# A change to a kernel

A Trainium2 kernel in raw Bass. Each change is traced through the code before it is run; then its result is given, and at the end why.

## The inputs

From the reference program:

~~~python
D_MODEL = 1024
BATCH = 1
SEQ = 512
DEPTH = 2
CHUNK = 64
REC_CHUNK = 16
Q_BLOCK = 128
N_MEM = 256
EPS = 1e-6
MASK_VALUE = -1e30
LB_FLOOR = 1e-30
MLA_HEADS = 4
MLA_Q_LORA = 256
MLA_KV_LORA = 256
MLA_NOPE = 128
MLA_ROPE = 64
MLA_V = 128
MLA_QK = MLA_NOPE + MLA_ROPE
ROPE_THETA = 10000.0
GLA_HEADS = 4
GLA_DK = 32
GLA_DV = 64
GLA_GATE_RANK = 16
GLA_TAU = 16.0
HGRN_HEADS = 4
HGRN_DK = 64
HGRN_DV = 64
D_MIX = MLA_HEADS * MLA_V + GLA_HEADS * GLA_DV + HGRN_HEADS * HGRN_DV
IN_SIZES = (
    MLA_Q_LORA, MLA_KV_LORA, MLA_ROPE,
    GLA_HEADS * GLA_DK, GLA_HEADS * GLA_DK, GLA_HEADS * GLA_DV,
    GLA_GATE_RANK, GLA_HEADS * GLA_DV,
    HGRN_HEADS * HGRN_DK, HGRN_HEADS * HGRN_DK,
    HGRN_HEADS * HGRN_DV, HGRN_HEADS * HGRN_DV,
)
P_IN = sum(IN_SIZES)
CA_HEADS = 4
CA_HEAD_DIM = 128
D_FF = 2816
CONV_WIDTH = 3
kernel_name = 'hybrid_mla_gla_hgrn2_memory_convglu'
~~~

The reference program's inputs, by name, type and shape:

~~~text
x: float32 [1, 512, 1024]
mem: float32 [1, 256, 1024]
positions: int32 [1, 512]
norm_mix: float32 [2, 1024]
w_in: float32 [2, 1024, 2384]
mla_q_lat_norm: float32 [2, 256]
w_q_up: float32 [2, 256, 768]
mla_kv_lat_norm: float32 [2, 256]
w_kv_up: float32 [2, 256, 1024]
mla_q_norm: float32 [2, 192]
mla_k_norm: float32 [2, 192]
gla_w_gate: float32 [2, 16, 128]
gla_b_gate: float32 [2, 128]
gla_out_norm: float32 [2, 64]
hgrn_lb_logits: float32 [2, 256]
hgrn_out_norm: float32 [2, 64]
w_mix_out: float32 [2, 1024, 1024]
norm_ca: float32 [2, 1024]
norm_mem: float32 [2, 1024]
w_ca_q: float32 [2, 1024, 512]
w_ca_kv: float32 [2, 1024, 1024]
ca_q_norm: float32 [2, 128]
ca_k_norm: float32 [2, 128]
w_ca_out: float32 [2, 512, 1024]
norm_ffn: float32 [2, 1024]
w_ffn_in: float32 [2, 1024, 5632]
ffn_conv_w: float32 [2, 3, 2816]
ffn_conv_b: float32 [2, 2816]
w_ffn_out: float32 [2, 2816, 1024]
~~~

## The kernel

This version passes the check below. Parts that the changes do not touch are left out, as marked.

~~~python
def build_trunk(nc, A, out):
    import concourse.bass as bass
    from concourse import mybir
    from contextlib import ExitStack
    import math
    import numpy as np
    f32, f32r, bf16 = mybir.dt.float32, mybir.dt.float32r, mybir.dt.bfloat16
    i32, u8 = mybir.dt.int32, mybir.dt.uint8
    ACT, ALU, AX = mybir.ActivationFunctionType, mybir.AluOpType, mybir.AxisListType
    P = 128
    DEPTH, D, P_IN = A["w_in"].shape
    SEQ = A["x"].shape[1]
    NM = A["mem"].shape[1]
    NT, KD, MT = SEQ // P, D // P, NM // P
    QL, KVL = A["w_q_up"].shape[1], A["w_kv_up"].shape[1]
    NH = 4
    NOPE = VD = P
    QK = A["w_q_up"].shape[2] // NH
    ROPE = QK - NOPE
    GDK, GDV = A["gla_w_gate"].shape[2] // NH, A["gla_out_norm"].shape[1]
    RANK = A["gla_w_gate"].shape[1]
# ... lines 22 to 24 left out
    FC = DFF // P
# ... lines 26 to 40 left out
    ROPE_LR = ROPE + RANK
    rows_of, at = {}, 0
# ... lines 43 to 45 left out
        rows_of[name] = (at, n)
        at += n
    ROWS = at
# ... lines 49 to 54 left out
    slabs, slab_at = [], {}
    def slab(name, nk, cols, src):
        slab_at[name] = len(slabs)
# ... lines 58 to 107 left out
    def half_of(name, w, nk_all, half, k0=0):
        for n in range((nk_all + 1) // 2):
            nk = min(2, nk_all - 2 * n)
            slab((name, half, n), nk, HALF, cut(w, k0 + 2 * n, nk, half * HALF, HALF))
    for half in range(2):
# ... lines 113 to 127 left out
    for half in range(2):
# ... lines 129 to 133 left out
        for half in range(2):
            half_of(("ffo", g), A["w_ffn_out"], FCG, half, k0=g * FCG)
    NS = len(slabs)
    RAW, SPLIT, SLAB = 3, 3, 1024
    with ExitStack() as ctx:
        def sb(name, shape, dt=f32):
            return ctx.enter_context(nc.sbuf_tensor(name, shape, dt))
# ... lines 141 to 144 left out
        ident = sb("ident", [P, P])
        ones = sb("ones", [P, P])
        pair_eye = sb("pair_eye", [P, P])
        LEVELS = (2, 4, 8, 16, 32, 64)
# ... lines 149 to 156 left out
        gains_all = sb("gains_all", [P, DEPTH, ROWS + 1])
        nope_gains = sb("nope_gains", [P, 2, DEPTH])
# ... lines 159 to 165 stand in the diff
        base = nc.sbuf_base - ARENA
        def place(name, kb, shape, dt=f32):
            size = 4 * int(np.prod(shape[1:]))
            assert int(kb * KB) + size <= ARENA, name
            return nc.alloc_sbuf_tensor_at(name, shape, dt, offset=base + int(kb * KB))
        x_hi = place("x_hi", 0, [P, KD, SEQ], f32r)
        x_lo = place("x_lo", 16, [P, KD, SEQ], f32r)
        R0, R1, R2, R3, R4, R5, R6 = 32, 48, 72, 80, 104, 125, 141
# ... lines 174 to 176 left out
        gate_tmp = place("gate_tmp", R6 + 14, [P, SEQ])
# ... lines 178 to 184 left out
        lat = place("lat", R1, [P, 4, SEQ])
# ... lines 186 to 190 left out
        q_tok, k_tok = place("q_tok", R3, [P, NT, NH * QK]), place("k_tok", R3 + 12, [P, NT, NH * QK])
        q_sq = place("q_sq", R1, [P, NT, NH * QK])
        k_sq = place("k_sq", R0 + 8, [P, NT, NH * NOPE])
        ya_hi, ya_lo = place("ya_hi", R3 + 4, [P, NH, SEQ], f32r), place("ya_lo", R3 + 12, [P, NH, SEQ], f32r)
        yb_hi, yb_lo = place("yb_hi", R1 + 8, [P, NH, SEQ], f32r), place("yb_lo", R1 + 16, [P, NH, SEQ], f32r)
        Qx = [[place(f"Qx{x}_{i}", kb, [P, NH, SEQ]) for i, kb in enumerate((16 * x, 16 * x + 8))] for x in range(2)]
        qk = place("qk", R3 + 12, [P, 3, SEQ])
        decay_x = place("decay_x", R3 + 20, [P, 3, SEQ // 2])
        o_tok = place("o_tok", R1, [P, NT, 512])
        k_hat = place("k_hat", R1 + 8, [P, 3, NT, P])
        state = place("state", R1 + 14, [P, NT - 1, 512])
        o_sq = place("o_sq", R1 + 20, [P, 2, 512])
        Q, K = place("Q", R4, [P, 3, SEQ]), place("K", R4 + 6, [P, 3, SEQ])
        decay = place("decay", R4 + 12, [P, 3, SEQ])
        decay_m = place("decay_m", R4 + 18, [P, 3, SEQ // 2])
        rope_lr = place("rope_lr", R4 + 18, [ROPE_LR, SEQ])
        bv_tok = place("bv_tok", R5, [P, NT, NH * GDV])
# ... lines 208 to 214 stand in the diff
        cq_tok = place("cq_tok", R3 + 8, [P, NT, NH * P])
        cqT = place("cqT", R3 + 16, [P, NH, SEQ])
# ... lines 217 to 223 left out
        conv_silu = [place(f"conv_silu{i}", 85 + 2 * i, [P, SEQ]) for i in range(2)]
# ... lines 225 to 231 stand in the diff
        pos_i = place("pos_i", R4 + 2, [P, NT], i32)
        pos_f = place("pos_f", R4 + 3, [P, NT])
        ang = place("ang", R4 + 4, [P, NT, ROPE // 2])
# ... lines 235 to 239 left out
        pb = [ctx.enter_context(nc.psum_tensor(f"bank{i}", [P, 512], f32)) for i in range(8)]
# ... lines 241 to 251 left out
        S = {n: ctx.enter_context(nc.semaphore(n)) for n in names}
# ... lines 253 to 255 left out
        def gain_of(layer, name, n):
            c = rows_of[name][0] + n
            return gains_all[:, layer, c:c + 1]
# ... lines 259 to 267 left out
            def link(ins):
                count[0] += 1
                ins.then_inc(sem, 1)
                eng.wait_ge(sem, count[0])
# ... lines 272 to 278 left out
        DIAG = 516
# ... lines 280 to 290 stand in the diff
            if m <= 2:
                return (decay if m == 1 else decay_m)[rows_, f, 0:n]
# ... lines 293 to 295 left out
        PER_LAYER = dict(
# ... lines 297 to 299 left out
            gate_mm=1, diag_mm=2, score_mm=20, probsT_mm=20, pv_mm=2 * NH, sweep_mm=4 * len(LEVELS), khat_t=3, u_mm=NT - 1,
# ... lines 301 to 303 left out
            diag_evac=2, score_exp=20, probsT_evac=20, pv_hi=2 * NH, qx_done=2 * len(LEVELS), khat_evac=3, o_sq_done=NT, o_evac=NT, o_r=NT,
# ... lines 305 to 308 left out
            o_done=NT, yT_lo=4, h_added=8 * NT, m_lo_done=KD, ck_ss=1, ck_done=1, cq_ss=NT, gate_ready=FC, act_ready=FC,
            a_lo_done=FC)
        def past(layer, name):
            return layer * PER_LAYER[name]
        with nc.Block() as block:
            arrivals, total = [], [0] * RAW
            @block.sync
            def _(sp):
                def x_tile(t):
                    sp.dma_start(x_tok[:, t, :], A["x"][0, t * P:(t + 1) * P, :]).then_inc(x_in[t], 16)
                def small_rows():
                    for name, (r0, n) in rows_of.items():
# ... lines 321 to 325 left out
                        sp.dma_start(rows[r0 - KD:r0 - KD + n, :, :], src).then_inc(S["rows_in"], 16)
# ... lines 327 to 331 left out
                for layer in range(DEPTH):
                    for i, (nk, cols, src) in enumerate(slabs):
# ... lines 334 to 339 left out
                        if i == slab_at["mix", 1, 0]:
# ... lines 341 to 344 left out
                            for m in range(MT):
                                sp.dma_start(mem_tok[:, m, :], A["mem"][0, m * P:(m + 1) * P, :]).then_inc(S["mem_in"], 16)
# ... lines 347 to 355 left out
                for half in range(2):
                    for t in range(NT):
                        sp.wait_ge(S["h_added"], DEPTH * PER_LAYER["h_added"] - NT * (2 - half) + t + 1)
# ... lines 359 to 374 left out
                pool.tensor_tensor(even[0], odd[1], even[2], ALU.mult).then_inc(S["pair_prod"], 1)
# ... lines 376 to 378 left out
            def score_base(pool, x):
                v = small[:, DIAG:DIAG + 16 * NT].rearrange("p (two n e) -> p n e two", two=2, n=NT)
                for n in range(NT):
                    pool.tensor_tensor((scores_g, scores_h)[x][:, n].rearrange("p h (c two) -> p h c two", two=2),
                                       pair_eye[:, :].rearrange("p (c two) -> p c two", two=2).unsqueeze(1).to_broadcast([P, NH, P // 2, 2]),
# ... lines 384 to 395 stand in the diff
# ... lines 396 to 474 left out
            released = {}
            freed, count = {}, {}
            @block.tensor
            def _(pe):
                def turn_rows(src, n):
                    for l in range(DEPTH):
                        mm = pe.transpose(pb[6][:, l * P:l * P + n], src[0:n, l, :], ident[0:n, 0:n])
                    mm.then_inc(S["rows_t"], 1)
# ... lines 483 to 487 left out
                for layer in range(DEPTH):
                    def mark(ins, sem):
                        ins.then_inc(sem, 1)
                        count[id(sem)] = count.get(id(sem), 0) + 1
                        return sem, count[id(sem)]
                    def claim(b):
                        if b in freed:
                            pe.wait_ge(*freed[b])
                    def use(name):
                        nk, cols, _ = slabs[slab_at[name]]
                        i = layer * NS + slab_at[name]
                        pe.wait_ge(S["lo_split"], i + 1)
                        return [w[i % SPLIT][:, 0:nk * cols].rearrange("p (k c) -> p k c", k=nk) for w in (w_hi, w_lo)]
                    def product(o, a, b, first, last):
                        (ah, al), (bh, bl) = a, b
                        pe.matmul(o, ah, bh, start=first, stop=False)
                        pe.matmul(o, ah, bl, start=False, stop=False)
                        return pe.matmul(o, al, bh, start=False, stop=last)
# ... lines 506 to 525 left out
                    def turn_x_first():
                        for t in range(NT):
                            turn_x(0, t, 7)
                        freed[7] = (S["h_in"], KD)
                    def spread_r(n):
                        claim(4)
                        if layer == 0 and n == 0:
                            pe.wait_ge(S["r_diag_done"], 1)
                            src = r_diag[:, :, :].rearrange("p t c -> p (t c)")
                        else:
                            pe.wait_ge(S["h_sq_sum"], past(layer, "h_sq_sum") + 2 * n)
                            src = h_sq[:, 0, :]
                        mark(pe.matmul(pb[4][:, :], ones[:, :], src, start=True, stop=True), S["r_mm"])
                        freed[4] = (S["r_bc_done"], past(layer, "r_bc_done") + n + 1)
                    def r_columns(n):
                        claim(6)
                        pe.wait_ge(S["h_sq_sum"], past(layer, "h_sq_sum") + n)
                        for t in range(NT):
                            mm = pe.matmul(pb[6][:, t:t + 1], h_sq[:, 0, t * P:(t + 1) * P], ones[:, 0:1], start=True, stop=True)
                        mark(mm, S["r_cols_mm"])
                        freed[6] = (S["r_done"], past(layer, "r_done") + n + 1)
# ... lines 547 to 555 left out
                    def feature_chunk(name, b, w, done, evac, cols=P):
                        claim(b)
                        wh, wl = use(name)
                        for k in range(KD):
                            pe.wait_ge(S["x_lo_done"], past(layer, "x_lo_done") + w * KD + k + 1)
                            mm = product(pb[b][0:cols, :], (wh[:, k, :], wl[:, k, :]), (x_hi[:, k, :], x_lo[:, k, :]),
# ... lines 562 to 567 stand in the diff
                        for i, n in enumerate(names):
                            if i in before:
                                before[i]()
                            wh, wl = use(n)
                            for kk in range(slabs[slab_at[n]][0]):
                                if ready is not None:
                                    pe.wait_ge(*ready(k))
# ... lines 575 to 588 left out
                    def attend(base, banks, groups, score, n_keys, q_from, values, pT, pr, steps=None, between=lambda i: None):
# ... lines 590 to 592 left out
                        for i in steps or range(items + pv_after(base)):
# ... lines 594 to 613 left out
                            if 0 <= j < items and j % n_groups == n_groups - 1:
# ... lines 615 to 623 left out
                                mark(mm, S["pv_mm"])
                                freed[b] = (S["pv_lo"], past(layer, "pv_lo") + base // MLA_ITEMS * NH + hd + 1)
# ... lines 626 to 646 stand in the diff
                    pe.wait_ge(S["lat_sq_sum"], past(layer, "lat_sq_sum") + 2)
# ... lines 648 to 654 left out
                    pe.wait_ge(S["rope_lr_done"], past(layer, "rope_lr_done") + 1)
# ... lines 656 to 664 left out
                    token_group([("kv_up", 1)], 4, NH * P, L, 2, None, S["v_mm"], (S["v_evac"], past(layer, "v_evac") + 0))
# ... lines 666 to 675 stand in the diff
                            pe.wait_ge(S["qk_done"], past(layer, "qk_done") + z * NT + t + 1)
                            b = 2 * (t % 2)
                            claim(b)
# ... lines 679 to 687 left out
                    def tok_unit(name, group, k, ts):
                        wh, wl = use((name, k // 2))
# ... lines 690 to 706 left out
                    def diagonals(pair):
                        claim(3)
                        if pair:
                            pe.wait_ge(S["pair_prod"], past(layer, "pair_prod") + 1)
                        else:
                            pe.wait_ge(S["qk_prod"], past(layer, "qk_prod") + 1)
                        for n in range(NT):
                            for f in range(3):
                                c, hs = (8 * n, slice(0, NH)) if f == 0 else (8 * n + NH + 2 * (f - 1), slice(NH, NH + 2))
                                mm = pe.matmul(pb[3][:, c:c + hs.stop - hs.start], qk[:, f, n * P:(n + 1) * P], head_of[:, hs],
                                               start=True, stop=True)
# ... lines 718 to 725 stand in the diff
                    pe.wait_ge(S["qkT_evac"], past(layer, "qkT_evac") + 4 * NT)
# ... lines 727 to 734 left out
                    def mix_units(where):
                        for u in range(mixed[0], mixed[0] + MIX_UNITS[where]):
                            k, c = u // NT, u % NT
                            wh, wl = use(("mix", 0, k // 2))
                            if k == 0:
                                claim(4 + c)
                            if c == 0:
                                pe.wait_ge(S["pv_lo"], past(layer, "pv_lo") + k + 1)
                            mm = product(pb[4 + c][:, :], (wh[:, k % 2, c * P:(c + 1) * P], wl[:, k % 2, c * P:(c + 1) * P]),
                                         (ya_hi[:, k, :], ya_lo[:, k, :]), k == 0, False)
                            if k % 2 and c == NT - 1:
                                released[layer * NS + slab_at["mix", 0, k // 2]] = mark(mm, S["slab_used"])
                        mixed[0] += MIX_UNITS[where]
# ... lines 748 to 787 left out
                    for n in range(NT):
# ... lines 789 to 804 left out
                                           start=(n == 0 and hh == 0), stop=(hh == 2 * NH - 1), skip_group_check=True)
# ... lines 806 to 834 stand in the diff
                    memory_half(0)
                    token_group([("caq", n) for n in range(KD // 2)], 0, NH * P, X, 0, lambda k: (S["x_lo_done"], past(layer, "x_lo_done") + KD + k + 1),
                                S["cq_mm"], (S["cq_evac"], past(layer, "cq_evac") + 0), before={2: lambda: r_columns(1)})
# ... lines 838 to 868 left out
                    project("cao", NH, lambda k: (S["pv_lo"], past(layer, "pv_lo") + NH + k + 1), X, H_ADDS, 0, k0=NH)
                    project("cao", NH, None, X, H_ADDS, 1, k0=NH)
                    for g in range(FG):
# ... lines 872 to 881 stand in the diff
                            project(("ffo", g), FCG, lambda k: (S["a_lo_done"], past(layer, "a_lo_done") + g * FCG + k + 1), (a_hi, a_lo),
                                    (2 + g) * H_ADDS, half, turned=layer < DEPTH - 1)
            @block.scalar
            def _(act_):
# ... lines 886 to 895 left out
                def gains_in(r0, r1, n):
                    act_.wait_ge(S["rows_t"], n)
                    act_.activation(gains_all[:, :, r0:r1], pb[6][:, 0:DEPTH * P].rearrange("p (l r) -> p l r", l=DEPTH)[:, :, 0:r1 - r0],
                                    ACT.Copy).then_inc(S["gains_ready"], 1)
                    act_.wait_ge(S["gains_ready"], n)
                gains_in(0, KD, 1)
                act_.wait_ge(S["constants_made"], 1)
                for layer in range(DEPTH):
                    def split_through(i):
                        while nsplit[0] <= min(i, DEPTH * NS - 1):
                            k = nsplit[0]
                            n = slabs[k % NS][0] * slabs[k % NS][1]
                            act_.wait_ge(raw_in[k % RAW], arrivals[k])
                            if k >= SPLIT:
                                act_.wait_ge(*released[k - SPLIT])
                            act_.activation(w_hi[k % SPLIT][:, 0:n], raw[k % RAW][:, 0:n], ACT.Copy).then_inc(S["hi_split"], 1)
                            nsplit[0] += 1
                    def ahead(name):
                        split_through(layer * NS + slab_at[name] + SPLIT - 1)
                    def inverse_rms(dst, tmp, ss, n, done):
                        link(act_.activation(tmp, ss, ACT.Ln, bias=eps_c[:, 0:1], scale=1.0 / n))
                        act_.activation(dst, tmp, ACT.Exp, scale=-0.5).then_inc(done, 1)
                    LOG_EXP = "natural_log_exp_and_others"
                    def norm(w, name, ks):
                        for k in ks:
# ... lines 921 to 928 stand in the diff
                        act_.wait_ge(S["r_cols_mm"], past(layer, "r_cols_mm") + n)
                        inverse_rms(small[:, r_col + 8:r_col + 12], small[:, r_col + 4:r_col + 8], pb[6][:, 0:NT], D, S["r_done"])
# ... lines 931 to 933 left out
                    def attend(base, banks, groups, n_keys, scale, pT, pr, y, turns_first, between):
# ... lines 935 to 937 left out
                        def exponentials(i):
# ... lines 939 to 942 left out
                            for t in groups[i % n_groups]:
                                n, st = n_keys(t), ATT + base // MLA_ITEMS * NH * NT + hd * NT + t
                                ex = act_.activation(pr[i % FLIGHT][:, c:c + n], pb[score_banks[i % len(score_banks)]][:, c:c + n], ACT.Exp,
                                                     bias=small[:, st + 32:st + 33], scale=scale(hd, t),
# ... lines 947 to 949 left out
                        def turned(j):
# ... lines 951 to 980 left out
                    if layer == 0:
                        split_through(0)
                        for k in range(KD):
                            act_.wait_ge(S["hT_mm"], k + 1)
                            act_.activation(x_hi[:, k, :], pb[k][:, :], ACT.Copy, scale=gain_of(0, "norm_mix", k)).then_inc(S["x_hi_done"], 1)
                        split_through(1)
                        for k in range(1, KD):
                            act_.wait_ge(S["x_lo_done"], k + 1)
# ... lines 989 to 1001 left out
# ... lines 1002 to 1010 stand in the diff
                        act_.activation(lat_sq[:, n, :], lat[:, n, :], ACT.Square).then_inc(S["lat_sq_done"], 1)
                        g_ = gain_of(layer, "mla_q_lat_norm", n) if n < 2 else gain_of(layer, "mla_kv_lat_norm", n - 2)
                        act_.activation(lat_hi[:, n, :], lat[:, n, :], ACT.Copy, scale=g_).then_inc(S["lat_hi_done"], 1)
# ... lines 1014 to 1052 left out
                    for t in range(NT):
# ... lines 1054 to 1060 stand in the diff
                        act_.wait_ge(S["qk_ss"], past(layer, "qk_ss") + NT + t + 1)
                        inverse_rms(small[:, c + 128:c + 132], small[:, c + 96:c + 100], small[:, c + 64:c + 68], QK, S["qk_r"])
                    ahead(("bvr", 0))
                    act_.wait_ge(S["gate_min"], past(layer, "gate_min") + 1)
                    act_.activation(decay[:, 0, :], decay[:, 0, :], ACT.Exp, scale=1.0 / TAU).then_inc(S["gate_done"], 1)
                    def qkT(z, ts):
                        dn, dr = ((qT_n, qT_r), (kT_n, kT_r))[z]
                        for t in ts:
                            b = 2 * (t % 2)
                            act_.wait_ge(S["qkT_mm"], past(layer, "qkT_mm") + 2 * (z * NT + t) + 1)
                            act_.activation(dn[:, :, t * P:(t + 1) * P], pb[b][:, :].rearrange("p (h q) -> p h q", h=NH),
                                            ACT.Copy, scale=gain_of(layer, "mla_qk_nope", 0) if z else 1.0).then_inc(S["qkT_evac"], 1)
# ... lines 1073 to 1085 left out
                    act_.activation(decay[:, 1:3, :], decay[:, 1:3, :], ACT.Sigmoid).then_inc(S["f_sig"], 1)
# ... lines 1087 to 1097 left out
                        act_.activation(sg_tok[:, t, 0:256], pb[4 + t][:, 256:512], ACT.Silu, scale=r_mix(t)).then_inc(S["tok_evac"], 1)
# ... lines 1099 to 1106 stand in the diff
                        if i == 2:
                            ahead(("cig", 1))
# ... lines 1109 to 1140 left out
                    for f in range(3):
                        act_.wait_ge(S["khat_t"], past(layer, "khat_t") + f + 1)
                        act_.activation(k_hat[:, f], pb[f][:, :].rearrange("p (n q) -> p n q", n=NT), ACT.Copy).then_inc(S["khat_evac"], 1)
# ... lines 1144 to 1190 left out
                    for r in range(2):
                        act_.wait_ge(S["ckT_mm"], past(layer, "ckT_mm") + r + 1)
                        act_.activation(ckT[:, 2 * r:2 * r + 2, :], pb[2 + r][:, :].rearrange("p (h q) -> p h q", h=2), ACT.Copy,
                                        scale=gain_of(layer, "ca_k_norm", 0)).then_inc(S["ckT_evac"], 1)
                    ahead(("ckv", 1, 1))
                    for t in range(NT):
                        act_.wait_ge(S["cqT_mm"], past(layer, "cqT_mm") + t + 1)
                        act_.activation(cqT[:, :, t * P:(t + 1) * P], pb[4 + t][:, :].rearrange("p (h q) -> p h q", h=NH),
                                        ACT.Copy, scale=gain_of(layer, "ca_q_norm", 0)).then_inc(S["cqT_evac"], 1)
# ... lines 1200 to 1216 left out
                    for g in range(FG):
                        for c in range(FCG):
                            n = g * FCG + c
# ... lines 1220 to 1226 stand in the diff
                                    act_.activation(h_tok[:, i // 2, i % 2 * HALF:(i % 2 + 1) * HALF], pb[4 + i % 4][:, :], ACT.Copy
# ... lines 1228 to 1230 left out
                            act_.wait_ge(S["act_ready"], past(layer, "act_ready") + n + 1)
                            act_.activation(a_hi[:, c, :], act[n % 2][:, :], ACT.Copy).then_inc(S["a_hi_done"], 1)
                        if g == FG - 1 and layer + 1 < DEPTH:
                            act_.preload_act_table_set(LOG_EXP)
# ... lines 1235 to 1240 stand in the diff
            @block.vector
            def _(dve):
# ... lines 1243 to 1286 left out
                for layer in range(DEPTH):
# ... lines 1288 to 1345 left out
                    def add_to_h(base, half, between=lambda c: None):
                        if base == 0 and layer == 0:
                            dve.wait_ge(S["h_in"], KD)
                        for c in range(NT):
                            k = half * NT + c
                            dve.wait_ge(S["proj_mm"], past(layer, "proj_mm") + base + k + 1)
                            dve.tensor_tensor(h[:, k, :], h[:, k, :], pb[PROJ_BANKS[base // H_ADDS][half] + c][:, :], ALU.add).then_inc(S["h_added"], 1)
                            between(c)
# ... lines 1354 to 1396 left out
                        dve.tensor_tensor(lat[:, n, :], pb[n][:, :], r_bc[:, :], ALU.mult).then_inc(S["lat_evac"], 1)
# ... lines 1398 to 1415 left out
                    def query(t):
# ... lines 1417 to 1422 left out
                        rope = rope_of(q_tok, t)
# ... lines 1424 to 1429 left out
                    def shared_rope_key():
# ... lines 1431 to 1437 left out
                        dve.tensor_reduce(small[:, R_KR:R_KR + NT], sq, AX.X, ALU.add).then_inc(S["kr_done"], 1)
# ... lines 1439 to 1445 left out
                    def key(t):
                        nope, rope = nope_of(k_tok, t), rope_of(k_tok, t)
# ... lines 1448 to 1450 left out
                        dve.tensor_tensor(rope, kr_rot[:, t, :].unsqueeze(1).unsqueeze(1).to_broadcast([P, 2, 2, ROPE]),
                                          factor.to_broadcast([P, 2, 2, ROPE]), ALU.mult).then_inc(S["qk_done"], 1)
# ... lines 1453 to 1464 left out
                    for t in range(NT):
                        feature(t + 1)
                        key_squares(t)
# ... lines 1468 to 1474 stand in the diff
# ... lines 1475 to 1483 left out
                    def next_queries(x, m):
                        f = slice(1, 3) if x else slice(0, 1)
                        if m == 0:
                            ins = dve.tensor_tensor(Q[:, f, :], Q[:, f, :], decay[:, f, :], ALU.mult)
                        else:
                            q = odd_blocks(Q[:, f, :], m)
                            d = block_decay(m, slice(0, P), f).rearrange("p f (b two) -> p f b two", two=2)[:, :, :, 0:1]
                            ins = dve.tensor_tensor(q, q, d.to_broadcast([P, 1 + x, SEQ // (2 * m), m]), ALU.mult)
# ... lines 1492 to 1503 left out
                    for li, m in enumerate(LEVELS):
# ... lines 1505 to 1509 left out
                        for x, sc in enumerate((scores_g, scores_h)):
                            if li == 0:
                                dve.wait_ge(S["scores_base"], past(layer, "scores_base") + NT * (x + 1))
                            for two in range(2):
                                dve.wait_ge(S["sweep_mm"], past(layer, "sweep_mm") + 4 * li + 2 * x + two + 1)
                                bank = pb[2 * x + two][:, :].rearrange("p (f c m) -> p f c m", f=2 * NH, m=m)
                                pair = sc[:, 2 * two:2 * two + 2].rearrange("p n h q -> p (n h) q")
                                dve.copy_predicated(odd_blocks(pair, m), mask, bank).then_inc(S["swept"], 1)
                    dve.wait_ge(S["zeroed"], past(layer, "zeroed") + 5)
                    for n in range(NT - 1):
                        dve.wait_ge(S["u_mm"], past(layer, "u_mm") + n + 1)
                        for hh in range(2 * NH):
# ... lines 1522 to 1526 left out
                            else:
                                st = dve.scalar_tensor_tensor(state[r, n, c], state[r, n - 1, c], block_decay(P, r, f)[:, n:n + 1],
# ... lines 1529 to 1535 left out
                    def gated(n):
# ... lines 1537 to 1542 left out
                        dve.tensor_tensor(o_tok[:, n, :], o_tok[:, n, :], sg_tok[:, n, :], ALU.mult).then_inc(S["o_done"], 1)
# ... lines 1544 to 1548 left out
                    for c in range(4):
                        dve.wait_ge(S["yT_hi"], past(layer, "yT_hi") + c + 1)
# ... lines 1551 to 1561 stand in the diff
                    keys = ckv_tok[:, :, 0:HALF].rearrange("p m (h x) -> p m h x", h=NH)
                    key_r = small[:, R_CK + 16:R_CK + 24].rearrange("p (m h) -> p m h", m=MT).unsqueeze(3)
                    dve.wait_ge(S["ckv_evac"], past(layer, "ckv_evac") + MT)
# ... lines 1565 to 1568 left out
                    dve.tensor_tensor(keys, keys, key_r.to_broadcast([P, MT, NH, P]), ALU.mult).then_inc(S["ck_done"], 1)
# ... lines 1570 to 1584 left out
                    for g in range(FG):
                        for c in range(FCG):
# ... lines 1587 to 1590 left out
                            dve.wait_ge(S["ffn_mm"], past(layer, "ffn_mm") + 2 * n + 1)
                            dve.tensor_tensor(gi[:, CONV - 1:], pb[4 * g + 2 * (n % 2)][:, :], r_bc[:, :], ALU.mult).then_inc(S["gate_ready"], 1)
                            dve.wait_ge(S["gate_ready"], past(layer, "gate_ready") + n + 1)
# ... lines 1594 to 1601 left out
                            dve.tensor_tensor(act[n % 2][:, :], conv_silu[n % 2][:, :], up_s[n % 2][:, :], ALU.mult).then_inc(S["act_ready"], 1)
# ... lines 1603 to 1632 left out
~~~

## The check

Each version is built for the chip and then run in the instruction-level simulator with its race detector on. The run must end, and the outputs must be finite and agree with the reference within bounds. A version can fail by a data race, a semaphore race, a deadlock, NaN or inf, wrong values, a read of memory that it has not written, or a refusal by the build. The simulator fills memory that was never written with NaN and refuses most reads of bytes that still belong to an earlier tile.

## Change 1, to the kernel above

~~~diff
--- before.py
+++ after.py
@@ -159,7 +159,7 @@
         spread = sb("spread", [P, SPREAD])
         w_gate = sb("w_gate", [ROPE_LR, NH * GDK])
         r_bc = sb("r_bc", [P, SEQ])
-        small = sb("small", [P, 588])
+        small = sb("small", [P, 604])
         KB = 1024
         ARENA = 157 * KB
         arena = sb("arena", [P, ARENA // 4])
@@ -208,7 +208,7 @@
         ci_tok = place("ci_tok", R5 + 4, [P, NT, NH * HDV])
         sg_tok = place("sg_tok", R5 + 8, [P, NT, 512])
         mem_tok = place("mem_tok", R0, [P, MT, D])
-        m_hi, m_lo = place("m_hi", R1, [P, KD, NM], f32r), place("m_lo", R1 + 8, [P, KD, NM], f32r)
+        m_hi, m_lo = place("m_hi", R1, [P, KD, NM], f32r), place("m_lo", R5 + 4, [P, KD, NM], f32r)
         ckv_tok = place("ckv_tok", R2, [P, MT, D])
         ckv_sq = place("ckv_sq", R3, [P, MT, NH, P])
         ckT = place("ckT", R3 + 4, [P, NH, NM])
@@ -225,7 +225,7 @@
         up_s = [place(f"up_s{i}", 89 + 2 * i, [P, SEQ]) for i in range(2)]
         act = [place(f"act{i}", 93 + 2 * i, [P, SEQ]) for i in range(2)]
         mix_rows, rows = place("mix_rows", R4 + 17, [KD, DEPTH, P]), place("rows", R4 + 20, [P, DEPTH, P])
-        junk = place("junk", R5 + 8, [P, D], bf16)
+        junk = place("junk", R5 + 1, [P, D], bf16)
         junk_v = place("junk_v", R5 + 4, [P, NH, QK], bf16)
         lb_rows = place("lb_rows", R4 + 0, [DEPTH * 2, P])
         lb_t = place("lb_t", R4 + 1, [P, 8, 2, DEPTH])
@@ -280,11 +280,11 @@
         FLIGHT = 3
         def pv_after(base):
             return FLIGHT + (2 if base else 1)
-        PROJ_BANKS = ((4, 0), (0, 4), (4, 0), (0, 4))
+        PROJ_BANKS = ((4, 0), (4, 0), (4, 0), (0, 4))
         MLA_BANKS, CA_BANKS = ((0, 1), (2,), (3,)), ((4, 5, 3), (6, 7), (0, 1))
         CIG_UNITS = {1: 4, **{i: 1 for i in range(3, 15)}}
         EXPANDS = 9
-        MIX_UNITS = {"sweep": 1, "k_hat": 2, "u": 4, "o": 4}
+        MIX_UNITS = {"sweep": 1, "k_hat": 2, "u": 4, "o": 3, "y": 1}
         U_BANKS, O_BANKS = (3, 0, 1), (2, 3, 0, 1)
         def block_decay(m, rows_, f):
             n = SEQ // m
@@ -384,12 +384,12 @@
                                        v[:, n, NH * x:NH * (x + 1), :].unsqueeze(2).to_broadcast([P, NH, P // 2, 2]), ALU.mult
                                        ).then_inc(S["scores_base"], 1)
             def score_bases(pool, layer):
-                pool.wait_ge(S["diag_evac"], past(layer, "diag_evac") + 2)
-                score_base(pool, 0)
                 pool.wait_ge(S["cig_half"], past(layer, "cig_half") + 1)
                 for x in range(2):
                     pool.memset(Qx[x][0][:, :, :], 0.0).then_inc(S["zeroed"], 1)
-                score_base(pool, 1)
+                pool.wait_ge(S["diag_evac"], past(layer, "diag_evac") + 2)
+                for x in range(2):
+                    score_base(pool, x)
             def recurrences(pool, layer):
                 pool.wait_ge(S["score_mm"], past(layer, "score_mm") + MLA_ITEMS)
                 pool.memset(state[:, :, :], 0.0).then_inc(S["zeroed"], 1)
@@ -562,6 +562,18 @@
                                          k == 0, k == KD - 1)
                         released[layer * NS + slab_at[name]] = mark(mm, done)
                         freed[b] = evac
+                    def chunk_pair(names, banks, w, dones, evacs):
+                        for ks in (range(KD // 2), range(KD // 2, KD)):
+                            for name, b, done, evac in zip(names, banks, dones, evacs):
+                                if ks[0] == 0:
+                                    claim(b)
+                                wh, wl = use(name)
+                                for k in ks:
+                                    pe.wait_ge(S["x_lo_done"], past(layer, "x_lo_done") + w * KD + k + 1)
+                                    mm = product(pb[b][:, :], (wh[:, k, :], wl[:, k, :]), (x_hi[:, k, :], x_lo[:, k, :]), k == 0, k == KD - 1)
+                                if ks[-1] == KD - 1:
+                                    released[layer * NS + slab_at[name]] = mark(mm, done)
+                                    freed[b] = evac
                     def token_group(names, b0, cols, x, k0, ready, done, evac, nt=NT, before={}, x2=None, k2=None, opened=False, turned=False):
                         nk_all = sum(slabs[slab_at[n]][0] for n in names)
                         k = 0
@@ -626,21 +638,24 @@
                             between(i)
                     if layer == 0:
                         transpose_x()
-                    for n in range(4):
-                        feature_chunk(("lat", n), n, 0, S["lat_mm"], (S["lat_evac"], past(layer, "lat_evac") + n + 1))
-                        if n == 1:
-                            if layer == 0:
-                                claim(6)
-                                pe.wait_ge(S["rows_in"], 16 * (len(rows_of) - 2))
-                                turn_rows(rows, ROWS - KD)
-                                freed[6] = (S["gains_ready"], 2)
-                                turn_x_first()
-                            else:
-                                r_columns(0)
-                                spread_r(0)
-                            feature_chunk("rope", 5, 0, S["rope_mm"], (S["rope_lr_done"], past(layer, "rope_lr_done") + 1), ROPE_LR)
-                            if layer == 0:
-                                spread_r(0)
+                    def lat_evac(n):
+                        return (S["lat_evac"], past(layer, "lat_evac") + n + 1)
+                    if layer == 0:
+                        for n in range(2):
+                            feature_chunk(("lat", n), n, 0, S["lat_mm"], lat_evac(n))
+                        claim(6)
+                        pe.wait_ge(S["rows_in"], 16 * (len(rows_of) - 2))
+                        turn_rows(rows, ROWS - KD)
+                        freed[6] = (S["gains_ready"], 2)
+                        turn_x_first()
+                    else:
+                        chunk_pair([("lat", n) for n in range(2)], (0, 1), 0, [S["lat_mm"]] * 2, [lat_evac(n) for n in range(2)])
+                    feature_chunk("rope", 5, 0, S["rope_mm"], (S["rope_lr_done"], past(layer, "rope_lr_done") + 1), ROPE_LR)
+                    if layer:
+                        r_columns(0)
+                    spread_r(0)
+                    for n in range(2, 4):
+                        feature_chunk(("lat", n), n, 0, S["lat_mm"], lat_evac(n))
                     X = (x_hi, x_lo)
                     feature_chunk(("feat", 0), 0, 0, S["feat_mm"], (S["feat_evac"], past(layer, "feat_evac") + 1))
                     claim(1)
@@ -666,10 +681,10 @@
                     for n in range(1, len(FEATS)):
                         feature_chunk(("feat", n), n % 4, 0, S["feat_mm"], (S["feat_evac"], past(layer, "feat_evac") + n + 1))
                         if n == 2:
-                            claim(4)
+                            claim(7)
                             pe.wait_ge(S["spread_in"], past(layer, "spread_in") + 16 * (1 + len(spread_of)))
-                            mark(pe.matmul(pb[4][:, :], w_gate[ROPE:ROPE_LR, :], rope_lr[ROPE:ROPE_LR, :], start=True, stop=True), S["gate_mm"])
-                            freed[4] = (S["gate_min"], past(layer, "gate_min") + 1)
+                            mark(pe.matmul(pb[7][:, :], w_gate[ROPE:ROPE_LR, :], rope_lr[ROPE:ROPE_LR, :], start=True, stop=True), S["gate_mm"])
+                            freed[7] = (S["gate_min"], past(layer, "gate_min") + 1)
                     def transpose_qk(z, ts):
                         src = (q_tok, k_tok)[z]
                         for t in ts:
@@ -718,8 +733,8 @@
                         mark(mm, S["diag_mm"])
                         freed[3] = (S["diag_evac"], past(layer, "diag_evac") + pair + 1)
                     def dense_between(i):
-                        if i in (2, 5):
-                            diagonals(i == 5)
+                        if i in (2, 7):
+                            diagonals(i == 7)
                         first = sum(CIG_UNITS.get(j, 0) for j in range(i))
                         for u in range(first, first + CIG_UNITS.get(i, 0)):
                             tok_unit("cig", 1, u // 2, (2 * (u % 2), 2 * (u % 2) + 1))
@@ -806,29 +821,36 @@
                         mark(mm, S["o_mm"])
                         freed[b] = (S["o_evac"], past(layer, "o_evac") + n + 1)
                     mix_units("o")
+                    def turn_o(n, c):
+                        pe.wait_ge(S["o_done"], past(layer, "o_done") + n + 1)
+                        return pe.transpose(pb[c][:, n * P:(n + 1) * P], o_tok[:, n, c * P:(c + 1) * P], ident[:, :])
+                    for cs in (O_BANKS[0:2], O_BANKS[2:3], O_BANKS[3:4]):
+                        for c in cs:
+                            claim(c)
+                        for n in range(NT - 1):
+                            for c in cs:
+                                turn_o(n, c)
                     for c in range(4):
-                        claim(c)
-                        for n in range(NT):
-                            pe.wait_ge(S["o_done"], past(layer, "o_done") + n + 1)
-                            mm = pe.transpose(pb[c][:, n * P:(n + 1) * P], o_tok[:, n, c * P:(c + 1) * P], ident[:, :])
-                        mark(mm, S["yT_mm"])
+                        mark(turn_o(NT - 1, c), S["yT_mm"])
                         freed[c] = (S["yT_lo"], past(layer, "yT_lo") + c + 1)
-                    def project(name, nk, ready, x, base, half, k0=0, x2=None, k2=None, turned=True):
+                    mix_units("y")
+                    def project(name, nk, ready, x, base, half, k0=0, before={}, x2=None, k2=None, turned=True):
                         token_group([(name, half, n) for n in range((nk + 1) // 2)], PROJ_BANKS[base // H_ADDS][half], HALF, x, k0, ready,
-                                    S["proj_mm"], (S["h_added"], past(layer, "h_added") + base + NT * half), x2=x2, k2=k2, turned=turned)
+                                    S["proj_mm"], (S["h_added"], past(layer, "h_added") + base + NT * half), before=before, x2=x2, k2=k2, turned=turned)
                     YA, YB = (ya_hi, ya_lo), (yb_hi, yb_lo)
                     token_group([("mix", 0, n) for n in range(2, 4)], 4, HALF, YB, 0, lambda k: (S["yT_lo"], past(layer, "yT_lo") + k + 1),
                                 S["proj_mm"], (S["h_added"], past(layer, "h_added")), opened=True, turned=True)
-                    project("mix", KD, None, YA, 0, 1, x2=YB, k2=NH)
-                    pe.wait_ge(S["mem_in"], past(layer, "mem_in") + 16 * MT)
-                    for c in range(KD // 2):
-                        claim(4 + c)
-                        for k in range(2):
-                            for m in range(MT):
-                                mm = pe.transpose(pb[4 + c][:, k * NM + m * P:k * NM + (m + 1) * P],
-                                                  mem_tok[:, m, (2 * c + k) * P:(2 * c + k + 1) * P], ident[:, :])
-                        mark(mm, S["memT_mm"])
-                        freed[4 + c] = (S["m_lo_done"], past(layer, "m_lo_done") + 2 * c + 2)
+                    def memory_turned():
+                        pe.wait_ge(S["mem_in"], past(layer, "mem_in") + 16 * MT)
+                        for c in range(KD // 2):
+                            claim(4 + c)
+                            for k in range(2):
+                                for m in range(MT):
+                                    mm = pe.transpose(pb[4 + c][:, k * NM + m * P:k * NM + (m + 1) * P],
+                                                      mem_tok[:, m, (2 * c + k) * P:(2 * c + k + 1) * P], ident[:, :])
+                            mark(mm, S["memT_mm"])
+                            freed[4 + c] = (S["m_lo_done"], past(layer, "m_lo_done") + 2 * c + 2)
+                    project("mix", KD, None, YA, 0, 1, before={3: memory_turned}, x2=YB, k2=NH)
                     def memory_half(half, before={}):
                         token_group([("ckv", half, n) for n in range(KD // 2)], 4 - 4 * half, HALF, (m_hi, m_lo), 0,
                                     lambda k: (S["m_lo_done"], past(layer, "m_lo_done") + k + 1), S["ckv_mm"], (S["ckv_evac"], past(layer, "ckv_evac") + MT * half), nt=MT, before=before)
@@ -872,10 +894,14 @@
                         for c in range(FCG):
                             n = g * FCG + c
                             b = 4 * g + 2 * (n % 2)
-                            feature_chunk(("gate", g, c), b, 2, S["ffn_mm"], (S["gate_ready"], past(layer, "gate_ready") + n + 1))
-                            feature_chunk(("up", g, c), b + 1, 2, S["ffn_mm"], (S["act_ready"], past(layer, "act_ready") + n + 1))
+                            evacs = [(S[e], past(layer, e) + n + 1) for e in ("gate_ready", "act_ready")]
                             if n == 0:
+                                chunk_pair([("gate", g, c), ("up", g, c)], (b, b + 1), 2, [S["ffn_mm"]] * 2, evacs)
+                                continue
+                            feature_chunk(("gate", g, c), b, 2, S["ffn_mm"], evacs[0])
+                            if n == 1:
                                 spread_r(1)
+                            feature_chunk(("up", g, c), b + 1, 2, S["ffn_mm"], evacs[1])
                             if layer == DEPTH - 1 and n in (1, 3):
                                 turn_back((n - 1, n))
                         for half in range(2):
@@ -921,8 +947,6 @@
                             act_.wait_ge(S["h_added"], past(layer, "h_added") + (w - 1 if w < 3 else 3) * H_ADDS + k + 1)
                             act_.activation(x_hi[:, k, :], h[:, k, :], ACT.Copy,
                                             scale=gain_of(layer + w // 3, name, k)).then_inc(S["x_hi_done"], 1)
-                        if w == 3 and ks[-1] == KD - 1:
-                            split_through((layer + 1) * NS + 1)
                         for k in ks:
                             act_.activation(h_sq[:, k, :], h[:, k, :], ACT.Square).then_inc(S["h_sq_done"], 1)
                     def r_of_columns(n, r_col):
@@ -1002,9 +1026,10 @@
                         act_.activation(cos[:, :, :], turns[:, :, :], ACT.Sin).then_inc(S["tables_done"], 1)
                         act_.preload_act_table_set(LOG_EXP)
                     else:
-                        ahead(("lat", 1))
+                        ahead("rope")
                         r_of_columns(0, R_MIX)
                         r_of_rows(0)
+                        ahead(("lat", 2))
                     for n in range(4):
                         ahead(("lat", n))
                         act_.wait_ge(S["lat_evac"], past(layer, "lat_evac") + n + 1)
@@ -1054,7 +1079,7 @@
                         ahead(("feat", t + 2))
                         if t == 2:
                             act_.wait_ge(S["gate_mm"], past(layer, "gate_mm") + 1)
-                            link(act_.activation(gate_tmp[:, :], pb[4][:, :], ACT.Abs, bias=gain_of(layer, "gla_b_gate", 0)))
+                            link(act_.activation(gate_tmp[:, :], pb[7][:, :], ACT.Abs, bias=gain_of(layer, "gla_b_gate", 0)))
                             link(act_.activation(gate_tmp[:, :], gate_tmp[:, :], ACT.Exp, scale=-1.0))
                             act_.activation(gate_tmp[:, :], gate_tmp[:, :], ACT.Ln, bias=ones[:, 0:1]).then_inc(S["gate_exp"], 1)
                         c = R_QK + 4 * (NT + t)
@@ -1099,8 +1124,8 @@
                     act_.preload_act_table_set(LOG_EXP)
                     ahead(("cig", 0))
                     def attention_between(i):
-                        if i in (2, 5):
-                            pair = i == 5
+                        if i in (2, 7):
+                            pair = i == 7
                             act_.wait_ge(S["diag_mm"], past(layer, "diag_mm") + pair + 1)
                             c = DIAG + 8 * NT * pair
                             act_.activation(small[:, c:c + 8 * NT], pb[3][:, 0:8 * NT], ACT.Copy).then_inc(S["diag_evac"], 1)
@@ -1220,7 +1245,9 @@
                             ahead(("gate", g, c))
                             ahead(("up", g, c))
                             if n == 0:
+                                ahead(("gate", g, 1))
                                 r_of_rows(1)
+                                ahead(("up", g, 1))
                             if layer == DEPTH - 1 and n in (2, 4):
                                 for i in range(2 * (n - 2), 2 * n):
                                     act_.wait_ge(S["hk_mm"], i + 1)
@@ -1235,6 +1262,7 @@
                             ahead((("ffo", g), 1, 3))
                             norm(3, "norm_mix", range(KD // 2))
                             ahead((("ffo", g), 1, FCG // 2 - 1))
+                            split_through((layer + 1) * NS + 1)
                             norm(3, "norm_mix", range(KD // 2, KD))
                         else:
                             ahead((("ffo", g), 1, FCG // 2))
@@ -1468,7 +1496,7 @@
                         if t:
                             key(t - 1)
                     dve.wait_ge(S["gate_exp"], past(layer, "gate_exp") + 1)
-                    link(dve.tensor_scalar(decay[:, 0, :], pb[4][:, :], gain_of(layer, "gla_b_gate", 0), 0.0, ALU.add, ALU.min))
+                    link(dve.tensor_scalar(decay[:, 0, :], pb[7][:, :], gain_of(layer, "gla_b_gate", 0), 0.0, ALU.add, ALU.min))
                     dve.tensor_tensor(decay[:, 0, :], decay[:, 0, :], gate_tmp[:, :], ALU.subtract).then_inc(S["gate_min"], 1)
                     key(NT - 1)
                     feature(len(FEATS) - 1)
@@ -1551,11 +1579,11 @@
                         dve.tensor_tensor(yb_lo[:, c, :], pb[c][:, :], yb_hi[:, c, :].bitcast(f32), ALU.subtract
                                           ).then_inc(S["yT_lo"], 1)
                     add_with_norm(0, 0, 1, "norm_ca")
-                    add_to_h(0, 1)
                     for k in range(KD):
                         dve.wait_ge(S["m_hi_done"], past(layer, "m_hi_done") + k // 2 * 2 + 2)
                         dve.scalar_tensor_tensor(m_lo[:, k, :], pb[4 + k // 2][:, (k % 2) * NM:(k % 2 + 1) * NM], gain_of(layer, "norm_mem", k),
                                                  m_hi[:, k, :].bitcast(f32), ALU.mult, ALU.subtract).then_inc(S["m_lo_done"], 1)
+                    add_to_h(0, 1)
                     for k in range(KD // 2, KD):
                         low_half(1, "norm_ca", k)
                     h_squares(1, 1)
~~~

### Trace

1. The hunks, in order.
- `small` grows from 588 to 604 columns.
- `m_lo` moves from R1+8 to R5+4, and `junk` from R5+8 to R5+1.
- `PROJ_BANKS[1]` becomes (4, 0). `MIX_UNITS` splits "o": 4 into "o": 3 and "y": 1.
- `score_bases`: the `cig_half` wait and the Qx memsets come before the `diag_evac` wait.
- New `chunk_pair`; the lat/rope/spread order on PE changes. The gate matmul moves from bank 4 to bank 7.
- `diagonals(1)` and its ACT copy move from step 5 to step 7.
- The o_tok transposes are reordered, and the last mix unit follows them. `memory_turned` runs before slab 3 of mix half 1.
- FFN chunk 0 becomes a pair, with `spread_r(1)` after gate 1. ACT `ahead` and `split_through` calls move to match.
- DVE: the gate reads bank 7, and the m_lo loop precedes `add_to_h(0, 1)`.

2. `small`: the growth is 64 bytes per partition. The diagonals occupy 516 to 580, inside either size. No full total can be formed, and the growth is small.

3. `m_lo` is KD*NM*4 = 8 KiB, now at 129..137 KB. It covers `ci_tok` (129..133) and the first half of `sg_tok` (133..141). PE reads of `ci_tok` precede its later transposes, and TensorE completes matmuls in program order. `sg_tok` is read by DVE before `o_done`; m_lo follows `m_hi_done`, hence memT, hence the turns that waited on `o_done`. The old place, 56..64, is `yb_hi`, still being read by mix half 1 at the new time, so the move is needed. `junk` is 126..128, inside `bv_tok` (125..129) and clear of m_lo. `junk_v` stays at 129 inside m_lo.

4. `PROJ_BANKS[1]`: cao half 0 takes banks 4..7 and half 1 takes 0..3. DVE reads `pb[PROJ_BANKS[base // H_ADDS][half] + c]` from the same table, so the two sides agree. The FFN g=0 banks 0..3 then claim `h_added`, which DVE supplies without needing the FFN.

5. `chunk_pair` for layer 1: lat 0 and lat 1 sit in two of three split slots, and both are marked in the second pass, lat 0 first. ACT `ahead("rope")` splits two slabs past rope. If PE's order is the slab order, that is index 4, needing the release of index 1, which PE gives before rope. r_columns follows rope, whose slab is index 2. No cycle. In the FFN, `ahead(("gate", g, 1))` needs the release of up 0, given by the pair; then `spread_r(1)` produces the r_mm that `r_of_rows(1)` awaits. The `ffn_mm` order stays gate, up.

6. Gate in bank 7: PE writes it after `claim(7)`, with `freed[7]` set by the v group on 4..7. ACT `Abs` and the DVE `tensor_scalar` both read `pb[7]`, DVE after `gate_exp`. Consistent.

7. `score_bases`: the zeroed order (2 first) and the scores_base order (x=0, then 1) are kept. CIG units before step 7 are 4+1+1+1+1 = 8, so slabs 0 and 1 only, the same need as at step 5 (6 units). A Pool wait on diagonal 2 asks for no further slab.

8. `diagonals(1)` at step 7. Is anything it uses changed between steps 5 and 7?
- attend runs `items + pv_after(base)` steps, and pv_after(0) = 3+1 = 4, so item j = i-4.
- `score_mm=20`. Causal key counts 128, 256, 384, 512 need at least three 512-column groups per head. Memory attention with 256 keys fits two tiles per bank, so two groups. 3*4 + 2*4 = 20, hence MLA has 12 items and n_groups = 3.
- The pv of a head is issued when `j % n_groups == n_groups - 1`: j = 2, i = 6 for head 0; i = 9 for head 1.
- `between(i)` is the last line of a step. At i=5 the diagonal preceded the first pv; at i=7 it follows it.
- Bank 3: `freed[b] = (S["pv_lo"], ...+ hd + 1)`, so `claim(3)` in `diagonals(1)` now waits for pv_lo 1.

9. What does pv_lo 1 write? `mix_units` waits `pv_lo` at k+1 and then reads `ya_hi[:, k, :]` and `ya_lo[:, k, :]`, so pv_lo k+1 stands for ya_lo block k being written. Addresses: R3 = 80.
- `ya_lo = place("ya_lo", R3 + 12, [P, NH, SEQ])` covers 92..100 KB; block 0 is 92..94.
- `qk = place("qk", R3 + 12, [P, 3, SEQ])` covers 92..98 KB; f = 0 is 92..94.
These are the same bytes. `diagonals` reads `qk[:, f, n*P:(n+1)*P]` for both pairs.

10. In the passing order, step 5 made PE wait `pair_prod` and read qk for the second pair before the pv of step 6. So pv_mm 1, pv_hi 1 and the DVE write of ya_lo block 0 all followed the Pool write and PE's reads. In the new order PE issues the head 0 pv at step 6 with no wait on `pair_prod`; that wait is now reached only at step 7. Then ACT pv_hi and DVE pv_lo write 92..94.

11. Is Pool's product still ordered against that write? `pool.tensor_tensor(even[0], odd[1], even[2], ALU.mult)` raises pair_prod and supplies the second pair that is read from `qk`; it must follow diagonal 0 at step 2. Steps 3 to 6 of PE need only the lo_split of cig slab 1. ACT's `ahead(("cig", 0))` before attention already covers slabs up to cig 2, so that split can complete before diagonal 0, and hence before the product. The Pool interleaving is left out, so an accidental ordering through a later split cannot be excluded. No printed wait orders Pool's write to qk against DVE's write to ya_lo.

12. Even if Pool comes first, `claim(3)` forces the DVE write of ya_lo block 0 to land before the second diagonal reads qk f=0. PE would then use attention residuals as the GLA odd-pair products, and the values are wrong. If Pool comes second, its product damages ya_lo. Both orders are harmful.

13. ACT at step 7 waits diag_mm 2, which needs pv_lo 1 and so pv_hi 1 from ACT. Whether pv_hi precedes `attention_between(7)` is in left-out lines; a hang there is only possible.

14. Turns: the claims of banks 2, 3, 0, 1 wait o_evac 1..4, then yT_mm is marked for c = 0..3. The mix units keep their sum (3+1 for 4). The last mix unit releases mix slab 1 only after the turns; whether ACT asks for it before o_r is left out.

15. Memory: `memory_turned` claims banks 4..7 on half 0's h_added, which DVE provides in `add_with_norm` before the m_lo loop. ACT's place for m_hi is left out; DVE's old order (m_lo before the second low_half) fits m_hi coming first.

16. Weighing: the certain fault is the alias of `qk` and `ya_lo`, once guarded by the diagonal preceding the first pv. It shows first as two unordered writes, Pool's to qk and DVE's to ya_lo, which the race detector should report. Wrong values are the next most likely outcome, if a hidden Pool order closes the race; a hang from step 13 is less likely. The forecast is a data race.

Verdict before the run: it fails with a data race (chance of passing: 13 in 100).

### Result

The version failed with a data race.

~~~text
RaceCondition: Single-core race (core 0)
WRITE(ya_lo_79) without proper synchronization with prior op WRITE(qk_86) which is Pool instruction #81, but this WRITE is only synchronized with Pool instructions through #71.
Prior Instruction I-836 :  PL TensorTensor wait:S[diag_mm]>=1 out=[dt.float32@qk_86_set:[[1536, 128], [2, 768]]] in=[dt.float32@Q_92_set+1:[[1536, 128], [2, 768]], dt.float32@K_93_set:[[1536, 128], [2, 768]]] op=AluOpType.mult  update:S[pair_prod]++1
Current Instruction I-12090 : DVE TensorTensor wait:S[pv_hi]>=1 out=[dt.float32r@ya_lo_79_set:[[2048, 128], [1, 512]]] in=[dt.float32@bank3_set:[[512, 128], [1, 512]], dt.float32@ya_hi_78_set:[[2048, 128], [1, 512]]] op=AluOpType.subtract  update:S[pv_lo]++1
~~~

## Trying a fix

Steps 9 to 11 found it: Pool's I-836 (instruction #81) writes qk_86, and DVE's I-12090 writes ya_lo_79 after pv_hi 1, synchronized with Pool only through #71. Step 5 is the last slot whose pair_prod wait precedes head 0's pv, so both engines return there.

~~~diff
--- before.py
+++ after.py
@@ -734,6 +734,6 @@
                         freed[3] = (S["diag_evac"], past(layer, "diag_evac") + pair + 1)
                     def dense_between(i):
-                        if i in (2, 7):
-                            diagonals(i == 7)
+                        if i in (2, 5):
+                            diagonals(i == 5)
                         first = sum(CIG_UNITS.get(j, 0) for j in range(i))
                         for u in range(first, first + CIG_UNITS.get(i, 0)):
@@ -1125,6 +1125,6 @@
                     ahead(("cig", 0))
                     def attention_between(i):
-                        if i in (2, 7):
-                            pair = i == 7
+                        if i in (2, 5):
+                            pair = i == 5
                             act_.wait_ge(S["diag_mm"], past(layer, "diag_mm") + pair + 1)
                             c = DIAG + 8 * NT * pair
~~~

At step 5 PE waits for pair_prod and reads qk before pv_mm 1, so DVE's write of ya_lo follows both Pool's write and those reads. Bank 3 is again claimed on diag_evac 1, and ACT copies at the same step. Pool's new memset order asks nothing of step 7. The remaining risk is a later fault the early stop hid: the last mix unit after the turns, or m_lo before add_to_h(0, 1), whose ACT partners are left out. Chance of passing: 76 in 100.

The patched version passed the check.

The pass confirms that with `diagonals` and its ACT copy back at step 5 the reported race is gone, and no fault hidden behind it shows. It was not run on a chip. The patch cures the fault by restoring a real wait chain, but gives up the move to step 7. The hunks it keeps are not proven one by one. The placement of `qk` or `ya_lo` is another place where a mend could be made.

## Why change 1 failed

The rule, as the message applies it, is that a write needs a wait chain from another engine's earlier write to the same bytes. Before the change, PE's `pair_prod` wait at step 5 gave that chain, because it preceded head 0's pv. A chip would likely be harmed too (not run): the engines synchronise only through semaphores, and by step 12 a Pool write that comes first still leaves wrong products.

The trace in hindsight. Steps 8 to 10 decided it, and their order of events holds: head 0's pv at i = 6, the second diagonal at 7.

Step 10's last sentence is wrong in part: only DVE's pv_lo write lands on 92..94, since `ya_hi` is placed at R3 + 4 and its block 0 is 84..86.

Step 8's 12 items and 3 groups were inferred from `score_mm=20`, since the loop lines are left out; the reported pair agrees. Step 11 rested on unseen Pool code, and the message closes its doubt about an accidental order. The message also answers step 13's open question for head 0: the reported DVE write had passed its wait for pv_hi 1, and diag_mm 2 cannot come before that write's own pv_lo 1, so ACT's pv_hi 1 does not stand behind the step 7 wait. Steps 6, 14 and 15 leaned on left-out lines; the patched version's pass shows no failure there in the simulator.

To carry over. When a consumer of a buffer is moved later past another producer's start, list every buffer placed on the same bytes and check which wait still orders the old writer and reader before the new writer.
